# A change to a kernel

A Trainium2 kernel in Tile. Each change is traced through the code before it is run; then its result is given, and at the end why.

## The inputs

From the reference program:

~~~python
D_MODEL = 2048
BATCH = 1
SEQ = 256
DEPTH = 1
CHUNK = 64
MEM_LEN = 256
D_MIX = D_MODEL
D_POOL = D_MIX // 2
POOL_WINDOWS = (2, 4, 8, 16)
N_POOL_GROUPS = len(POOL_WINDOWS)
POOL_GROUP = D_POOL // N_POOL_GROUPS
D_GLA = D_MIX - D_POOL
GLA_HEADS = 4
GLA_DV = D_GLA // GLA_HEADS
GLA_DK = GLA_DV // 2
D_GLA_K = GLA_HEADS * GLA_DK
GLA_GATE_RANK = 16
GLA_GATE_TEMP = 16.0
XATTN_HEADS = 4
XATTN_HEAD_DIM = D_MODEL // XATTN_HEADS
D_FF = ((8 * D_MODEL // 3 + 255) // 256) * 256
RMS_EPS = 1e-6
IN_SPLITS = (D_POOL,
             D_POOL + D_GLA_K,
             D_POOL + 2 * D_GLA_K,
             D_POOL + 2 * D_GLA_K + D_GLA,
             D_POOL + 2 * D_GLA_K + 2 * D_GLA)
IN_COLS = D_POOL + 2 * D_GLA_K + 2 * D_GLA + GLA_GATE_RANK
kernel_name = "hymba_pool_gla_macaron_memxattn"
_drawn_inputs = setup_inputs
def setup_inputs(seed: int = 0) -> dict:
    key = jax.random.key(seed)
    ks = jax.random.split(key, 32)
    def dense(k, shape, fan_in):
        return jax.random.normal(k, shape, jnp.float32) * (fan_in ** -0.5)
    def gain(k, shape):
        return 1.0 + 0.02 * jax.random.normal(k, shape, jnp.float32)
    L = DEPTH
    return {
        "x": jax.random.normal(ks[0], (BATCH, SEQ, D_MODEL), jnp.float32),
        "mem": jax.random.normal(ks[1], (BATCH, MEM_LEN, D_MODEL), jnp.float32),
        "ffn1_norm": gain(ks[2], (L, D_MODEL)),
        "ffn1_w_gate": dense(ks[3], (L, D_MODEL, D_FF), D_MODEL),
        "ffn1_w_up": dense(ks[4], (L, D_MODEL, D_FF), D_MODEL),
        "ffn1_w_down": dense(ks[5], (L, D_FF, D_MODEL), D_FF),
        "mix_norm": gain(ks[6], (L, D_MODEL)),
        "w_in": dense(ks[7], (L, D_MODEL, IN_COLS), D_MODEL),
        "pool_w": dense(ks[8], (L, N_POOL_GROUPS, POOL_GROUP, POOL_GROUP), POOL_GROUP),
        "pool_scale": 1.0 + 0.1 * jax.random.normal(ks[9], (L, D_POOL), jnp.float32),
        "gla_w_a2": dense(ks[10], (L, GLA_GATE_RANK, D_GLA_K), GLA_GATE_RANK),
        "gla_b_a": 0.1 * jax.random.normal(ks[11], (L, D_GLA_K), jnp.float32),
        "gla_head_norm": gain(ks[12], (L, D_GLA)),
        "w_out": dense(ks[13], (L, D_MIX, D_MODEL), D_MIX),
        "xattn_norm": gain(ks[14], (L, D_MODEL)),
        "mem_norm": gain(ks[15], (L, D_MODEL)),
        "xattn_w_q": dense(ks[16], (L, D_MODEL, D_MODEL), D_MODEL),
        "xattn_w_kv": dense(ks[17], (L, D_MODEL, 2 * D_MODEL), D_MODEL),
        "xattn_w_o": dense(ks[18], (L, D_MODEL, D_MODEL), D_MODEL),
        "ffn2_norm": gain(ks[19], (L, D_MODEL)),
        "ffn2_w_gate": dense(ks[20], (L, D_MODEL, D_FF), D_MODEL),
        "ffn2_w_up": dense(ks[21], (L, D_MODEL, D_FF), D_MODEL),
        "ffn2_w_down": dense(ks[22], (L, D_FF, D_MODEL), D_FF),
        "final_norm": gain(ks[23], (D_MODEL,)),
    }
def setup_inputs(seed=0):
    import zlib
    import numpy as np
    out = dict(_drawn_inputs(seed))
    spreads = {}
    factors = {'ffn1_norm': 5.649,
     'mix_norm': 3.272,
     'gla_b_a': 3.692,
     'gla_head_norm': 8.0,
     'xattn_norm': 8.0,
     'mem_norm': 8.0,
     'ffn2_norm': 21.445,
     'final_norm': 8.263}
    for name, (base, spread) in spreads.items():
        noise = np.random.default_rng([zlib.crc32(name.encode()), seed]).standard_normal(out[name].shape)
        drawn = base * np.exp(spread * noise) if base else spread * noise
        out[name] = __import__('jax').numpy.asarray(drawn.astype(out[name].dtype))
    for name, factor in factors.items():
        out[name] = (out[name] * factor).astype(out[name].dtype)
    return out
~~~

## The kernel

This version passes the check below. Parts that the changes do not touch are left out, as marked.

~~~python
from contextlib import ExitStack
import concourse.bass as bass
import concourse.tile as tile
from concourse import mybir
from concourse.masks import make_identity
F32 = mybir.dt.float32
F32R = mybir.dt.float32r
AF = mybir.ActivationFunctionType
ALU = mybir.AluOpType
AX = mybir.AxisListType
PSUM = bass.MemoryType.PSUM
P = 128
D = 2048
S = 256
M = 256
FF = 5632
KT = D // P
NB = 512
CH = 64
H = 4
DK = 128
DV = 256
EPS = 1e-6
XHD = D // H
WINDOWS = (2, 4, 8, 16)
PAD = 16
G_FFN1, G_MIX, G_X, G_MEM, G_FFN2, G_PS, G_HN, G_BA, G_END = 0, 16, 32, 48, 64, 80, 88, 96, 100
class Stream:
    AHEAD = 2
    RAW = 3
    FIRST = 4
    def __init__(self):
        self.items = []
        self.units = []
        self.pending = []
    def _flush(self):
        due = [f for n, f in self.pending if n <= 0]
        self.pending = [(n, f) for n, f in self.pending if n > 0]
        self.items += [(None, f) for f in due]
# ... lines 40 to 52 stand in the diff
                continue
# ... lines 54 to 62 stand in the diff
    st = Stream()
    head = ctx.enter_context(tc.tile_pool(name="head", bufs=1))
    main = ctx.enter_context(tc.tile_pool(name="main", bufs=1))
    wpool = ctx.enter_context(tc.tile_pool(name="wpool", bufs=1))
    const = ctx.enter_context(tc.tile_pool(name="const", bufs=1))
    tmp = ctx.enter_context(tc.tile_pool(name="tmp", bufs=1))
    psum = ctx.enter_context(tc.tile_pool(name="psum", bufs=4, space=PSUM))
    scope = {"stack": None}
    def open_scope(name):
        def f():
            scope["stack"] = ExitStack()
            scope["pool"] = scope["stack"].enter_context(
                tc.tile_pool(name=name, bufs=1, reuse_waits="tile")
            )
        return f
    def close_scope():
        scope["stack"].close()
        scope["stack"] = None
    def ptile(name):
        return psum.tile([P, 2, NB], F32, tag="ps", name=name)
    def four(ps):
        return ps.rearrange("p a (b c) -> p (a b) c", c=S)
    cnt = [0]
    def uid(s):
# ... lines 87 to 95 stand in the diff
        for s in shape[1:]:
            n *= s
        t = pool.tile([shape[0], -(-n // LINE) * LINE], dt, tag=tag, name=name, bufs=bufs)[:, :n]
        if len(shape) == 3:
            t = t.rearrange("p (a b) -> p a b", b=shape[2])
        elif len(shape) == 4:
            t = t.rearrange("p (a b c) -> p a b c", b=shape[2], c=shape[3])
# ... lines 103 to 122 stand in the diff
    sums = ctl("sums", [P, 2])
    chain = ctl("chain", [P, 2, 8])
    X = main.tile([P, 2, D], F32, tag="X", name="X")
    xs = main.tile([P, KT, 2, S], F32R, tag="xs", name="xs")
# ... lines 127 to 129 left out
    def bc(r, n=2):
        return r.unsqueeze(1).to_broadcast([P, n, r.shape[1]])
    def f32(ap):
        return ap.bitcast(F32)
    def rsqrt(dst, sums, n, w):
        v, r = chain[:, 0, :w], chain[:, 1, :w]
        nc.vector.tensor_scalar(
            out=v, in0=sums, scalar1=0.25 / n, scalar2=0.25 * EPS, op0=ALU.mult, op1=ALU.add
# ... lines 138 to 140 left out
        if w == 1:
            nc.vector.tensor_scalar(
                out=v, in0=v, scalar1=dst, scalar2=r, op0=ALU.mult, op1=ALU.add
            )
        else:
            nc.vector.tensor_tensor(out=v, in0=v, in1=dst, op=ALU.mult)
# ... lines 147 to 153 stand in the diff
        nc.tensor.matmul(ps[:, t * P : (t + 1) * P], ones, d, start=True, stop=True)
    def split_scaled(dst, kt, src, scale):
        hi = nc.scalar.activation(dst[:, kt, 0, :], src, AF.Copy, scale=scale)
        nc.vector.scalar_tensor_tensor(
            out=dst[:, kt, 1, :], in0=src, scalar=scale, in1=f32(dst[:, kt, 0, :]),
            op0=ALU.mult, op1=ALU.subtract,
        )
        return hi
    def split(hi, lo, src):
        nc.scalar.copy(hi, src)
        nc.vector.tensor_tensor(out=lo, in0=src, in1=f32(hi), op=ALU.subtract)
    def split_pair(dst, kt, src):
        split(dst[:, kt : kt + 2, 0, :], dst[:, kt : kt + 2, 1, :], src)
    def row_squares(src, c):
# ... lines 168 to 174 stand in the diff
        if spread_too:
            diag["R"] = [diagonal(Rcol[:, t : t + 1]) for t in range(2)]
    def spread_norm():
# ... lines 178 to 183 stand in the diff
        nc.scalar.copy(c, ps[:, :, S:])
        nc.vector.tensor_tensor(out=dst, in0=ps[:, :, :S], in1=c, op=ALU.add)
        if scale is not None:
            nc.vector.tensor_tensor(out=dst, in0=dst, in1=bc(scale), op=ALU.mult)
    def block_a(srcs, act, evict, delays=(0, 1)):
        n_k = 4 * len(srcs)
        held = {}
        def unit(gi):
            def fn(wh, wl):
                if gi == 0:
                    held["ps"] = [ptile(uid("pa")) for _ in range(2)]
                wh, wl = (w.rearrange("p (k n) -> p k n", n=NB) for w in (wh, wl))
                for kk in range(4):
                    k = 4 * gi + kk
                    last = k == n_k - 1
                    a = act[:, k]
                    for n in range(4):
                        ps = held["ps"][n // 2][:, n % 2, :]
                        cols = slice(n * P, (n + 1) * P)
                        parts = [(ps, wh[:, kk, cols], a.rearrange("p a b -> p (a b)")),
                                 (ps[:, S:], wl[:, kk, cols], a[:, 0, :])]
                        if last:
                            parts.reverse()
                        for i, (o, w, x) in enumerate(parts):
                            nc.tensor.matmul(
                                o, w, x, start=k == 0 and i == 0, stop=last and i == 1
                            )
            return fn
        for gi, src in enumerate(srcs):
# ... lines 213 to 215 left out
    def products(ps, act, k, h, wh, wl, first, last):
        tok = slice(h * P, (h + 1) * P)
        parts = [(act[:, k, 0, tok], wh), (act[:, k, 0, tok], wl), (act[:, k, 1, tok], wh)]
        for i, (a, w) in enumerate(parts):
            nc.tensor.matmul(ps, a, w, start=first and i == 0, stop=last and i == 2)
    def block_t(srcs, act, evict, delays=(0, 0)):
        n_k = 2 * len(srcs)
        held = {}
        def unit(gi):
            def fn(wh, wl):
                if gi == 0:
                    held["ps"] = [ptile(uid("pt")) for _ in range(2)]
                wh, wl = (w.rearrange("p (k j n) -> p k j n", j=2, n=NB) for w in (wh, wl))
                for j in range(2):
                    for kk in range(2):
                        k = 2 * gi + kk
                        for h in range(2):
                            products(held["ps"][j][:, h, :], act, k, h, wh[:, kk, j], wl[:, kk, j],
                                     k == 0, k == n_k - 1)
            return fn
        for gi, src in enumerate(srcs):
# ... lines 237 to 242 stand in the diff
        def unit(gi):
            def fn(wh, wl):
                if gi == 0:
                    held["ps"] = ptile(uid("pb"))
                wh, wl = (w.rearrange("p (k n) -> p k n", n=NB) for w in (wh, wl))
                for kk in range(4):
                    k = 4 * gi + kk
                    for h in range(2):
                        products(held["ps"][:, h, :], act, k, h, wh[:, kk], wl[:, kk],
                                 k == 0, k == n_k - 1)
            return fn
        for gi, src in enumerate(srcs):
            st.unit(src, unit(gi))
        st.op(lambda: evict(held["ps"]), delay)
    def wload(dst, w, k0, n, n0, cols=NB):
# ... lines 258 to 260 left out
    def wblock(w, n0, k0=0, nk=KT):
        def src(k):
# ... lines 263 to 265 left out
    def wwide(w, n0, k0=0, nk=KT):
        def src(k):
            def load(raw):
                raw = raw.rearrange("p (k n) -> p k n", n=2 * NB)
                if len(loaded) < 3:
                    for kk in range(2):
                        parts = (0, NB) if not loaded else (0,)
                        for c in parts:
                            n = 2 * NB // len(parts)
                            wload(raw[:, kk : kk + 1, c : c + n], w, k + kk, 1, n0 + c, n)
                            next(first_loads, None)
                else:
                    wload(raw, w, k, 2, n0, 2 * NB)
                loaded.append(1)
            return load
        return [src(k0 + k) for k in range(0, nk, 2)]
    def wtwo(wa, wb, n0, k0=0, nk=KT):
        def src(k):
            def load(raw):
                raw = raw.rearrange("p (k j n) -> p k j n", j=2, n=NB)
                for j, w in enumerate((wa, wb)):
# ... lines 287 to 293 stand in the diff
        for name, at, n in names:
            queue.dma_start(t[at : at + n, :], I[name].rearrange("o (k p) -> (o k) p", p=P))
    def turn_gains(lo, hi):
        ps = ptile(uid("pgain"))
        nc.tensor.transpose(ps[:, 0, :P], rows["gain"], ident)
        nc.vector.tensor_copy(gains[:, lo:hi], ps[:, 0, lo:hi])
    def load_x(c):
        cols = slice(c * S, (c + 1) * S)
        nc.sync.dma_start(X[:, :, cols], I["x"][0].rearrange("(h p) d -> p h d", p=P)[:, :, cols])
# ... lines 303 to 307 left out
    def x_chunk(c):
        v = ptile(uid("px"))[:, 0, :].rearrange("p (a b) -> p a b", a=2)
        k = 2 * c
        for j in range(2):
            for h in range(2):
                nc.tensor.transpose(
                    v[:, j, h * P : (h + 1) * P], X[:, h, (k + j) * P : (k + j + 1) * P], ident
                )
        for j in range(2):
            rows["hi", c] = split_scaled(xs, k + j, v[:, j, :], gcol(G_FFN1 + k + j))
    def x_squares(c):
        with tc.issue_after(rows["hi", c].ins):
            row_squares([X[:, h, c * S : (c + 1) * S] for h in range(2)], c)
    def more_gains():
        gain_columns(
            [("mix_norm", G_MIX, 16), ("xattn_norm", G_X, 16), ("mem_norm", G_MEM, 16),
# ... lines 324 to 331 stand in the diff
            nc.vector.scalar_tensor_tensor(
                out=x, in0=ps, scalar=scale, in1=x, op0=ALU.mult, op1=ALU.add
            )
        return evict
    def fold(c, gain):
        v = four(ptile(uid("px")))
# ... lines 338 to 343 left out
        for j in range(4):
            split_scaled(xs, 4 * c + j, v[:, j, :], gcol(gain + 4 * c + j))
        for h in range(2):
            q = tmp.tile([P, NB], F32, tag="j", name=uid("j"), bufs=2)
# ... lines 348 to 350 left out
    def into_x(w, act, scale, gain=None, k0=0, nk=KT, spread_too=True):
        for b in range(2):
            block_t(wwide(w, b * 2 * NB, k0, nk), act, residual(scale, b))
            if gain is not None:
# ... lines 355 to 375 stand in the diff
            v = four(ptile(uid("ph")))
            for i in range(4):
                for h in range(2):
                    nc.tensor.transpose(
                        v[:, i, h * P : (h + 1) * P], g[:, h, i * P : (i + 1) * P], ident
                    )
            split(ys[:, k : k + 4, 0, :], ys[:, k : k + 4, 1, :], v)
# ... lines 383 to 395 stand in the diff
    st.op(lambda: turn_gains(0, G_MIX))
    for c in range(8):
        st.op(lambda c=c: x_chunk(c), c - 1)
    for c in range(8):
        st.op(lambda c=c: x_squares(c), 6)
    st.op(lambda: finish_norm(8, False), 7)
    st.op(more_gains, 8)
# ... lines 403 to 417 stand in the diff
        return t[:, : 2 * (S + PAD)].rearrange("p (a b) -> p a b", a=2)
    def as_four(t):
        return t[:, : 4 * S].rearrange("p (a b) -> p a b", a=4)
    def ev_pool(b):
        def evict(p, ps):
            g = 2 * b + p
            w = WINDOWS[g]
# ... lines 425 to 431 stand in the diff
                nc.vector.tensor_tensor(
                    out=dst[:, :, lo:L], in0=src[:, :, lo:L], in1=src[:, :, lo - n : L - n], op=ALU.add
                )
                src, dst, other, n = dst, other, dst, 2 * n
            nc.vector.scalar_tensor_tensor(
                out=src[:, :, PAD : PAD + w - 1], in0=src[:, :, PAD : PAD + w - 1], scalar=float(w),
                in1=bc(invc[:, : w - 1]), op0=ALU.mult, op1=ALU.mult,
            )
            nc.vector.scalar_tensor_tensor(
                out=src[:, :, PAD:], in0=src[:, :, PAD:], scalar=1.0 / w, in1=u[:, :, PAD:],
                op0=ALU.mult, op1=ALU.subtract,
            )
            split_pair(ys, 8 + 2 * g, src[:, :, PAD:])
# ... lines 445 to 450 left out
    def pool_unit(wh, wl):
        wh, wl = (w.rearrange("p (g t d) -> p g t d", g=4, t=2) for w in (wh, wl))
        for g in range(4):
            ps = ptile(uid("pp"))
            for dt in range(2):
                parts = [(w, ct, a) for ct in range(2) for w, a in ((wh, 0), (wl, 0), (wh, 1))]
# ... lines 457 to 470 left out
    def split_a(w, raw):
        src = raw[:, : KT * 16].rearrange("p (k c) -> p k c", c=16)
# ... lines 473 to 475 left out
    def a_unit(w):
        ps = mix["pa"] = ptile(uid("pa"))
        w = w.rearrange("p (k c) -> p k c", c=P)
        for k in range(KT):
            nc.tensor.matmul(
                ps[:, 0, :], w[:, k, :], xs[:, k].rearrange("p a b -> p (a b)"),
                start=k == 0, stop=k == KT - 1,
            )
    def ev_a():
        ps = mix["pa"]
        c = ctile()
# ... lines 487 to 498 stand in the diff
            nc.scalar.activation(z[:, h, :], v[:, h, :], AF.Identity, bias=gcol(G_BA + h))
        nc.scalar.activation(e, z, AF.Abs)
        nc.scalar.activation(e, e, AF.Exp, scale=-1.0)
        nc.scalar.activation(e, e, AF.Ln, bias=1.0)
        nc.vector.scalar_tensor_tensor(
            out=z, in0=z, scalar=0.0, in1=e, op0=ALU.min, op1=ALU.subtract
# ... lines 505 to 511 stand in the diff
        E = mt("E", [P, 4 * 4])
        nc.scalar.activation(E, ends.rearrange("p a b -> p (a b)"), AF.Exp, scale=1.0 / 16)
        nc.vector.tensor_tensor(
            out=e.rearrange("p h (c t) -> p (h c) t", t=CH),
            in0=ends.to_broadcast([P, 16, CH]),
# ... lines 517 to 523 stand in the diff
        nc.vector.tensor_tensor(out=F[:, 0, :], in0=Ev[:, :, 1], in1=Ev[:, :, 2], op=ALU.mult)
        nc.vector.tensor_tensor(out=F[:, 1, :], in0=Ev[:, :, 2], in1=Ev[:, :, 3], op=ALU.mult)
        nc.vector.tensor_tensor(out=F[:, 2, :], in0=F[:, 0, :], in1=Ev[:, :, 3], op=ALU.mult)
    def ev_q(p, ps):
        if p == 0:
            mt("q", [P, H, S])
# ... lines 530 to 536 stand in the diff
            mt("k", [P, H, S])
        k = mix["k"][:, 2 * p : 2 * p + 2, :]
        joined(ps, k)
        nc.vector.tensor_tensor(out=k, in0=k, in1=mix["e"][:, 2 * p : 2 * p + 2, :], op=ALU.mult)
    block_a(wblock(w_in, 0), xs, ev_pool(0))
    block_a(wblock(w_in, NB), xs, ev_pool(1))
    st.unit(load_a, a_unit, split_a)
    st.op(ev_a)
    st.op(decay, 2)
    block_a(wblock(w_in, 2 * NB), xs, ev_q)
# ... lines 547 to 549 left out
        st.op(lambda g=g: pool_out(g))
    def ev_v(b):
        def evict(ps):
            if b == 0:
                mt("v", [P, 2, 2 * NB])
                s = mt("ST", [P, 2, S])
                nc.gpsimd.memset(s[64:128, 0, 0:CH], 0.0)
                nc.gpsimd.memset(s[64:128, 1, 2 * CH : 3 * CH], 0.0)
            for h in range(2):
                nc.scalar.activation(
                    mix["v"][:, h, b * NB : (b + 1) * NB], ps[:, h, :], AF.Copy, scale=Rcol[:, h : h + 1]
                )
# ... lines 562 to 567 left out
        at = (0, 3 * CH, 5 * CH)
# ... lines 569 to 576 left out
        ps = ptile(uid("pq"))
# ... lines 578 to 607 left out
    def head_norms(b):
# ... lines 609 to 618 left out
        mix["diag"] = [diagonal(r[:, i : i + 1]) for i in range(4)]
    def head_scale(b):
        ps = ptile(uid("ps"))
        for i in range(4):
            spread(ps[:, i // 2, :], i % 2, mix["diag"][i])
        for i in range(2):
            oz = mix["oz", b][:, 2 * i : 2 * i + 2, :]
            nc.vector.tensor_tensor(out=oz, in0=oz, in1=bc(ps[:, i, :S]), op=ALU.mult)
    def ev_g(b):
# ... lines 628 to 634 stand in the diff
                    out=t[:, vt, :], in0=mix["oz", b][:, 2 * p + vt, :], scalar=gcol(G_HN + 2 * h + vt),
                    in1=t[:, vt, :], op0=ALU.mult, op1=ALU.mult,
                )
            split_pair(ys, 8 + 2 * h, t)
        return evict
    for b in range(2):
        block_b(wblock(w_in, (4 + b) * NB), xs, ev_v(b))
# ... lines 642 to 646 left out
        st.op(lambda b=b: head_norms(b), 4)
        st.op(lambda b=b: head_scale(b), 5)
# ... lines 649 to 668 left out
    def mem_fold(c):
        v = four(ptile(uid("tm")))
        for j in range(4):
            for h in range(2):
                nc.tensor.transpose(
                    v[:, j, h * P : (h + 1) * P],
                    xa[f"mem{h}"][:, c * NB + j * P : c * NB + (j + 1) * P], ident,
                )
        for j in range(4):
            split_scaled(xs, 4 * c + j, v[:, j, :], gcol(G_MEM + 4 * c + j))
    st.op(mem_in, 2)
    st.op(mem_norm, 6)
    into_x(I["w_out"][0], ys, 1.0, G_X)
    w_q, w_kv, w_o = I["xattn_w_q"][0], I["xattn_w_kv"][0], I["xattn_w_o"][0]
# ... lines 683 to 689 stand in the diff
        if p == 0:
            xt("K", [P, 4, 2, M], F32R, tag="kv", bufs=2)
        t = ttile()
        joined(ps, t)
        split_pair(xa["K"], 2 * p, t)
    def ev_V(ps):
        V = xt("V", [P, 2, 2, XHD], F32R, tag="kv", bufs=2)
        split(V[:, :, 0, :], V[:, :, 1, :], ps)
    def logits(h):
        ps = ptile(uid("pl"))
        for t in range(2):
            tok = slice(t * P, (t + 1) * P)
            parts = [(d, a, b) for d in range(4) for a, b in ((0, 0), (0, 1), (1, 0))]
# ... lines 703 to 707 left out
        scale = XHD ** -0.5
# ... lines 709 to 721 left out
        ps = ptile(uid("pt"))
# ... lines 723 to 725 left out
                    ps[:, mtile, t * P : (t + 1) * P], xa["P"][:, t, mtile * P : (mtile + 1) * P], ident
# ... lines 727 to 729 left out
    def values(h):
        for p in range(2):
            ps = ptile(uid("pv"))
            for d in range(2):
                col = slice((2 * p + d) * P, (2 * p + d + 1) * P)
                parts = [(m, a, b) for m in range(2) for a, b in ((0, 0), (0, 1), (1, 0))]
# ... lines 736 to 741 left out
    for h in range(H):
        if h == H - 1:
            for c in range(4):
                st.op(lambda c=c: mem_fold(c), c + 2)
        block_a(wblock(w_q, h * NB), xs, ev_Q(h))
    for h in range(H):
        block_a(wblock(w_kv, h * NB), xs, ev_K)
        st.op(lambda h=h: logits(h), 2)
        st.op(lambda h=h: probs(h), 3)
# ... lines 751 to 761 stand in the diff
            down_end(wd, k0, nk)
        else:
            into_x(wd, ys, 0.5, None, k0, nk)
    def down_end(wd, k0, nk):
        acc_ps, kept = {}, []
        def mm(b, k, h, wh, wl):
            wh, wl = (w.rearrange("p (k j n) -> p k j n", j=2, n=NB) for w in (wh, wl))
            for j in range(2):
                nb = 2 * b + j
                if nb not in acc_ps:
# ... lines 772 to 775 left out
                if k == nk - 2:
                    end_evict(nb, h)
        def unit(b, k):
            def fn(wh, wl):
                for h in range(2):
                    mm(b, k, h, wh, wl)
            return fn
        def end_unit(b):
            def fn(wh, wl):
                kept.append((wh, wl))
                mm(b, nk - 2, 0, wh, wl)
# ... lines 787 to 794 stand in the diff
            )
            nc.scalar.activation(o, xn, AF.Square, accum_out=ss[:, h, nb : nb + 1])
            if nb < 3 or h == 0:
                nc.gpsimd.tensor_tensor(out=o, in0=xn, in1=fin["gB"][:, cols], op=ALU.mult)
        def row_factor(h):
            nc.vector.tensor_reduce(out=sums[:, h : h + 1], in_=ss[:, h, :4], axis=AX.X, op=ALU.add)
            rsqrt(Rcol[:, h : h + 1], sums[:, h : h + 1], D, 1)
        def finish(h, c, engine=None):
            cols = slice(c * NB, (c + 1) * NB)
            x, o, r = fin[c][:, h, :], X[:, h, cols], Rcol[:, h : h + 1]
            if h == 1 and c == 3:
                nc.vector.scalar_tensor_tensor(
                    out=o, in0=o, scalar=r, in1=fin["gB"][:, cols], op0=ALU.mult, op1=ALU.mult
                )
            elif engine is nc.scalar:
                nc.scalar.activation(o, x, AF.Copy, scale=r)
            else:
                nc.vector.tensor_scalar_mul(o, x, r)
            nc.sync.dma_start(out[0, h * P : (h + 1) * P, cols], o)
        def second_half():
            row_factor(0)
            finish(0, 0, nc.scalar)
            finish(0, 3)
            mm(0, nk - 2, 1, *kept[0])
            finish(0, 1, nc.scalar)
            finish(0, 2)
            mm(1, nk - 2, 1, *kept[1])
            row_factor(1)
            for c in range(4):
                finish(1, c, nc.scalar if c == 1 else None)
        def ready_sqrt():
            tc.keep_in_program_order(nc.scalar.activation(sums, Rcol, AF.Sqrt))
        st.op(ready_sqrt, 8)
        for b in range(2):
            for i, src in enumerate(wwide(wd, b * 2 * NB, k0, nk - 2)):
                st.unit(src, unit(b, 2 * i))
        for b in range(2):
# ... lines 832 to 864 stand in the diff
        'ffn2_w_up', 'ffn2_w_down', 'final_norm']
_OUT = (1, S, D)
def program(shapes):
    import concourse.bacc as _bacc
# ... lines 869 to 884 left out
~~~

## The check

Each version is built for the chip and then run in the instruction-level simulator with its race detector on. The run must end, and the outputs must be finite and agree with the reference within bounds. A version can fail by a data race, a semaphore race, a deadlock, NaN or inf, wrong values, a read of memory that it has not written, or a refusal by the build. The simulator fills memory that was never written with NaN and refuses most reads of bytes that still belong to an earlier tile. Tile gives a tile its slot at its first write; tiles of one tag take their slots in the order in which the code first writes them, while other ready work may be reordered; a deadlock over slots is found when the kernel is built.

## Change 1, to the kernel above

~~~diff
--- before.py
+++ after.py
@@ -40,13 +40,13 @@
     def op(self, f, after=0):
         self.pending.append((after, f))
         self._flush()
-    def unit(self, load, f, split=None):
+    def unit(self, load, f, split=None, prepare=None):
         self.items.append((len(self.units), f))
-        self.units.append((load, split))
+        self.units.append((load, split, prepare))
         self.pending = [(n - 1, h) for n, h in self.pending]
         self._flush()
-    def emit(self, load, split):
-        done, w = -1, {}
+    def emit(self, load, prepare, split):
+        done, w, late = -1, {}, []
         for u, f in self.items:
             if u is None:
                 f()
@@ -54,9 +54,20 @@
             ahead = 1 if u < self.FIRST else self.AHEAD
             while done < min(u + ahead, len(self.units) - 1):
                 done += 1
-                w[done] = split(done, self.units[done][1])
-                if done + self.RAW < len(self.units):
-                    load(done + self.RAW)
+                while late:
+                    late.pop(0)()
+                if done + 1 < len(self.units):
+                    prepare(done + 1, self.units[done + 1][2])
+                w[done], rest = split(done, self.units[done][1])
+                def finish(done=done, rest=rest):
+                    if rest:
+                        rest()
+                    if done + self.RAW < len(self.units):
+                        load(done + self.RAW)
+                if rest:
+                    late.append(finish)
+                else:
+                    finish()
             f(*w.pop(u))
 def build(ctx, tc, I, out):
     nc = tc.nc
@@ -87,9 +98,9 @@
         cnt[0] += 1
         return f"{s}{cnt[0]}"
     def ctile():
-        return tmp.tile([P, 2, S], F32, tag="c", name=uid("c"), bufs=2)
+        return scope["pool"].tile([P, 2, S], F32, tag="c", name=uid("c"), bufs=2)
     def ttile():
-        return tmp.tile([P, 2, S], F32, tag="t", name=uid("t"), bufs=3)
+        return scope["pool"].tile([P, 2, S], F32, tag="t", name=uid("t"), bufs=3)
     LINE = 32
     def whole_lines(pool, shape, dt, tag, name, bufs=1):
         n = 1
@@ -103,20 +114,14 @@
         return t
     def ctl(name, shape):
         return whole_lines(const, shape, F32, name, name)
-    ident = head.tile([P, 480], F32, tag="ident", name="ident")[:, :P]
+    ident = head.tile([P, P], F32, tag="ident", name="ident")
     make_identity(nc, ident)
     ones = const.tile([P, P], F32, tag="ones", name="ones")
     nc.vector.memset(ones, 1.0)
     invc = ctl("invc", [P, PAD])
     for t in range(PAD):
         nc.gpsimd.memset(invc[:, t : t + 1], 1.0 / (t + 1))
-    keep = const.tile([P, S], F32, tag="keep", name="keep")
-    nc.gpsimd.memset(keep, 1.0)
-    for c in range(S // CH):
-        nc.gpsimd.memset(keep[:, c * CH : c * CH + 1], 0.0)
     gains = ctl("gains", [P, G_END])
-    wa2 = const.tile([32, H * DK], F32, tag="wa2", name="wa2")
-    R = const.tile([P, S], F32, tag="R", name="R")
     Rcol = ctl("Rcol", [P, 2])
     Rm = ctl("Rm", [P, 2])
     ss = ctl("ss", [P, 2, 8])
@@ -147,7 +152,7 @@
             nc.vector.tensor_tensor(out=v, in0=v, in1=r, op=ALU.add)
         nc.vector.reciprocal(out=dst, in_=v)
     def diagonal(col):
-        d = tmp.tile([P, P], F32, tag="diag", name=uid("diag"), bufs=4)
+        d = scope["pool"].tile([P, P], F32, tag="diag", name=uid("diag"), bufs=4)
         nc.vector.tensor_scalar_mul(d, ident, col)
         return d
     def spread(ps, t, d):
@@ -168,7 +173,7 @@
         for h in range(2):
             j = tmp.tile([P, S], F32, tag="j", name=uid("j"), bufs=2)
             nc.scalar.activation(j, src[h], AF.Square, accum_out=ss[:, h, c : c + 1])
-    diag = {}
+    diag, rows = {}, {}
     def finish_norm(n, spread_too=True):
         nc.vector.tensor_reduce(out=sums, in_=ss[:, :, :n], axis=AX.X, op=ALU.add)
         rsqrt(Rcol, sums, D, 2)
@@ -178,6 +183,7 @@
         ps = ptile(uid("ps"))
         for t in range(2):
             spread(ps[:, 0, :], t, diag["R"][t])
+        R = rows["R"] = scope["pool"].tile([P, S], F32, tag="R", name=uid("R"))
         nc.vector.tensor_copy(R, ps[:, 0, :S])
     def joined(ps, dst, scale=None):
         c = ctile()
@@ -237,6 +243,115 @@
             st.unit(src, unit(gi))
         for j in range(2):
             st.op(lambda j=j: evict(j, held["ps"][j]), delays[j])
+    def part_sums(act, ext, i, g):
+        t = scope["pool"].tile([P, 4 * NB], F32, tag="T", name=uid("T"))
+        a = t[:, :NB].rearrange("p (k s) -> p k s", k=2)
+        e = t[:, NB : 2 * NB].rearrange("p (n s) -> p n s", n=4)
+        nc.vector.tensor_tensor(
+            out=a, in0=f32(act[:, 2 * g : 2 * g + 2, 0, :]), in1=f32(act[:, 2 * g : 2 * g + 2, 1, :]),
+            op=ALU.add,
+        )
+        a11, a21, a12, a22 = (a[:, k, h * P : (h + 1) * P] for k in range(2) for h in range(2))
+        nc.vector.tensor_tensor(out=e[:, 3], in0=a11, in1=a21, op=ALU.subtract)
+        nc.vector.tensor_tensor(out=e[:, 1], in0=a22, in1=a21, op=ALU.subtract)
+        nc.vector.scalar_tensor_tensor(
+            out=e[:, 2], in0=e[:, 1], scalar=-1.0, in1=a11, op0=ALU.mult, op1=ALU.subtract
+        )
+        nc.vector.tensor_tensor(out=e[:, 0], in0=a12, in1=e[:, 2], op=ALU.add)
+        split(ext[:, i, 0], ext[:, i, 1], e)
+    def add_weights(u, raw):
+        t = scope["pool"].tile([P, 4 * NB], F32, tag="T", name=f"T{u}")
+        w = raw.rearrange("p (b n) -> p b n", n=NB)
+        v = t.rearrange("p (b n) -> p b n", n=NB)
+        nc.vector.tensor_tensor(
+            out=v[:, 0:2], in0=w[:, 1:3], in1=w[:, 0:1].to_broadcast([P, 2, NB]), op=ALU.add
+        )
+        nc.vector.tensor_tensor(out=v[:, 2], in0=v[:, 0], in1=w[:, 2], op=ALU.add)
+        nc.vector.tensor_tensor(out=v[:, 3], in0=v[:, 2], in1=w[:, 3], op=ALU.add)
+        return t
+    def split_seven(u, raw, t):
+        th, tl = (
+            wpool.tile([P, 4 * NB], F32R, tag=n, name=f"{n}{u}", bufs=st.AHEAD + 1)
+            for n in ("wh", "wl")
+        )
+        split(th, tl, t)
+        parts = [x.rearrange("p (b n) -> p b n", n=NB) for x in (th, tl)]
+        def rest():
+            r = [scope["pool"].tile([P, 3 * NB], F32R, tag=n, name=f"{n}{u}") for n in ("xh", "xl")]
+            split(*r, raw[:, NB:])
+            parts.extend(x.rearrange("p (b n) -> p b n", n=NB) for x in r)
+        return [parts], rest
+    def seven(banks, act, ext, i, g, first, later, weights):
+        th, tl, rh, rl = weights
+        k0, k1, lo, hi = 2 * g, 2 * g + 1, slice(0, P), slice(P, S)
+        a11, a12, a22 = ([act[:, k, p, t] for p in range(2)] for k, t in ((k0, lo), (k1, lo), (k1, hi)))
+        n4, n1, s2, s3 = ([ext[:, i, p, n] for p in range(2)] for n in range(4))
+        table = {
+            "P1": (a11, rh[:, 0], rl[:, 0]), "P3": (n4, rh[:, 1], rl[:, 1]),
+            "P2": (a12, rh[:, 2], rl[:, 2]), "P5": (n1, th[:, 0], tl[:, 0]),
+            "P7": (s3, th[:, 1], tl[:, 1]), "P6": (s2, th[:, 2], tl[:, 2]),
+            "P4": (a22, th[:, 3], tl[:, 3]),
+        }
+        order = ("P1", "P7", "P5", "P6", "P2", "P3", "P4") if first else (
+            "P1", "P2", "P3", "P7", "P5", "P6", "P4")
+        for n in order:
+            (a, b), wh, wl = table[n]
+            for j, (x, w) in enumerate(((a, wh), (a, wl), (b, wh))):
+                nc.tensor.matmul(
+                    banks[n], x, w, start=first and j == 0,
+                    stop=not later and n in ("P1", "P5", "P6", "P7") and j == 2,
+                )
+    def block_s(srcs, act, ext, pairs, evict, delays=(0, 0)):
+        held, n = {}, len(srcs)
+        def open_banks():
+            a, b, c, d = (ptile(uid("pt")) for _ in range(4))
+            held["ps"] = (d, c)
+            held["parts"] = (a, b)
+            held["banks"] = {
+                "P1": a[:, 0], "P6": a[:, 1], "P7": b[:, 0], "P5": b[:, 1],
+                "P2": c[:, 0], "P4": c[:, 1], "P3": d[:, 0],
+            }
+        def unit_s(g):
+            def fn(weights):
+                if g == pairs[0]:
+                    open_banks()
+                seven(held["banks"], act, ext, pairs.index(g), g, g == pairs[0], g != pairs[-1],
+                      weights)
+            return fn
+        def unit_p(g):
+            def fn(wh, wl):
+                wh, wl = (w.rearrange("p (k j n) -> p k j n", j=2, n=NB) for w in (wh, wl))
+                for j in (1, 0):
+                    for h in range(2):
+                        for kk in range(2):
+                            fresh = (j, h) == (0, 1) and g == min(set(range(n)) - set(pairs)) and kk == 0
+                            products(held["ps"][j][:, h, :], act, 2 * g + kk, h, wh[:, kk, j],
+                                     wl[:, kk, j], fresh, g == n - 1 and kk == 1)
+            return fn
+        def combine():
+            e = held["e"] = scope["pool"].tile([P, 4, NB], F32, tag="sg", name=uid("sg"), bufs=2)
+            a, b = held["parts"]
+            nc.scalar.copy(e[:, 0], a[:, 0])
+            nc.vector.tensor_tensor(out=e[:, 3], in0=a[:, 1], in1=e[:, 0], op=ALU.add)
+            nc.vector.tensor_tensor(
+                out=e[:, 1:3], in0=b, in1=e[:, 3:4].to_broadcast([P, 2, NB]), op=ALU.add
+            )
+            nc.vector.tensor_tensor(out=e[:, 3], in0=b[:, 1], in1=e[:, 1], op=ALU.add)
+        def join(j):
+            e = held["e"][:, 0:2] if j else held["e"][:, 2:4]
+            nc.vector.tensor_tensor(
+                out=e, in0=held["ps"][j], in1=e, op=ALU.add if j else ALU.subtract
+            )
+            evict(j, e)
+        for g, src in enumerate(srcs):
+            if g in pairs:
+                st.unit(src, unit_s(g), split_seven, add_weights)
+                if g == pairs[-1]:
+                    st.op(combine)
+            else:
+                st.unit(src, unit_p(g))
+        for j in (1, 0):
+            st.op(lambda j=j: join(j), delays[j])
     def block_b(srcs, act, evict, delay=0):
         n_k = 4 * len(srcs)
         held = {}
@@ -287,7 +402,6 @@
                     wload(raw[:, :, j, :], w, k, 2, n0)
             return load
         return [src(k0 + k) for k in range(0, nk, 2)]
-    rows = {}
     def gain_columns(names, queue):
         t = rows["gain"] = scope["pool"].tile([P, P], F32, tag="gain", name=uid("gain"), bufs=2)
         nc.vector.memset(t, 0.0)
@@ -324,8 +438,6 @@
              ("ffn2_norm", G_FFN2, 16), ("pool_scale", G_PS, 8), ("gla_head_norm", G_HN, 8),
              ("gla_b_a", G_BA, 4)], nc.sync,
         )
-        for i in range(2):
-            nc.sync.dma_start(wa2[16 * i : 16 * i + 16, :], I["gla_w_a2"][0])
     def residual(scale, b):
         def evict(j, ps):
             x = X[:, :, (2 * b + j) * NB : (2 * b + j + 1) * NB]
@@ -355,21 +467,39 @@
                 for j in range(2):
                     st.op(lambda c=2 * b + j: fold(c, gain), 1)
         if gain is not None:
-            st.op(lambda: finish_norm(4, spread_too), 1)
+            st.op(lambda: finish_norm(4, spread_too), 2)
             if spread_too:
-                st.op(spread_norm, 2)
+                st.op(spread_norm, 3)
     FF_PARTS = ((0, 4), (4, 4), (8, 3))
+    PAIRS = (0, 2, 4)
+    def pair_sums(g, delay):
+        def f():
+            if g == PAIRS[0]:
+                rows["xe"] = scope["pool"].tile(
+                    [P, len(PAIRS), 2, 4, P], F32R, tag="xe", name=uid("xe")
+                )
+            part_sums(xs, rows["xe"], PAIRS.index(g), g)
+        st.op(f, delay)
+    class Ext:
+        def __getitem__(self, i):
+            return rows["xe"][i]
     def ffn(wg, wu, wd, down):
         gate = {}
-        def ev_gate(j, ps):
-            g = gate[j] = scope["pool"].tile([P, 2, NB], F32, tag="sg", name=uid("sg"), bufs=4)
+        def hidden():
+            e = scope["pool"].tile([P, 4, NB], F32, tag="sg", name=uid("sg"), bufs=2)
+            return {0: e[:, 2:4], 1: e[:, 0:2]}
+        def ev_gate(j, c, fresh):
+            if fresh and fresh == 1 + j:
+                gate["new"] = hidden()
+            g = gate["new"][j] if fresh else c
+            gate[j] = g
             for h in range(2):
-                nc.scalar.activation(g[:, h, :], ps[:, h, :], AF.Silu, scale=Rcol[:, h : h + 1])
-        def ev_up(j, ps):
+                nc.scalar.activation(g[:, h, :], c[:, h, :], AF.Silu, scale=Rcol[:, h : h + 1])
+        def ev_up(j, c):
             g = gate[j]
             for h in range(2):
                 nc.vector.scalar_tensor_tensor(
-                    out=g[:, h, :], in0=ps[:, h, :], scalar=Rcol[:, h : h + 1], in1=g[:, h, :],
+                    out=g[:, h, :], in0=c[:, h, :], scalar=Rcol[:, h : h + 1], in1=g[:, h, :],
                     op0=ALU.mult, op1=ALU.mult,
                 )
         def turn(g, k):
@@ -383,13 +513,22 @@
         for lo, n in FF_PARTS:
             for b in range(0, n - 1, 2):
                 n0 = (lo + b) * NB
-                block_t(wwide(wg, n0), xs, ev_gate)
-                block_t(wwide(wu, n0), xs, ev_up)
+                if lo == b == 0:
+                    block_t(wwide(wg, n0), xs, lambda j, ps: ev_gate(j, ps, 1))
+                else:
+                    block_s(wwide(wg, n0), xs, Ext(), PAIRS, lambda j, c: ev_gate(j, c, 0))
+                block_s(wwide(wu, n0), xs, Ext(), PAIRS, ev_up)
+                held = {}
+                st.op(lambda held=held: held.update(gate))
+                wait = PAIRS[-1] + 2 if b + 2 < n - 1 else 1
                 for j in range(2):
-                    st.op(lambda j=j, b=b: turn(gate[j], 4 * (b + j)), 1)
+                    st.op(lambda j=j, b=b, held=held: turn(held[j], 4 * (b + j)), wait)
             if n % 2:
                 def both(j, ps):
-                    (ev_up if j else ev_gate)(0, ps)
+                    if j:
+                        ev_up(0, ps)
+                    else:
+                        ev_gate(0, ps, 1)
                 block_t(wtwo(wg, wu, (lo + n - 1) * NB), xs, both)
                 st.op(lambda n=n: turn(gate[0], 4 * (n - 1)), 1)
             down(wd, 4 * lo, 4 * n, lo + n == FF // NB)
@@ -403,15 +542,26 @@
     st.op(lambda: turn_gains(G_MIX, G_END), 20)
     def down_first(wd, k0, nk, last):
         into_x(wd, ys, 0.5, G_MIX if last else None, k0, nk)
+    for g in PAIRS:
+        pair_sums(g, 5)
     ffn(I["ffn1_w_gate"][0], I["ffn1_w_up"][0], I["ffn1_w_down"][0], down_first)
-    st.op(close_scope, 2)
-    st.op(open_scope("s_mix"), 2)
+    st.op(close_scope, 1)
+    st.op(open_scope("s_mix"), 1)
     w_in = I["w_in"][0]
     mix = {}
     def mt(name, shape, tag=None, bufs=1):
         t = whole_lines(scope["pool"], shape, F32, tag or name, uid(name), bufs)
         mix[name] = t
         return t
+    def mixer_constants():
+        keep = mt("keep", [P, S])
+        nc.gpsimd.memset(keep, 1.0)
+        for c in range(S // CH):
+            nc.gpsimd.memset(keep[:, c * CH : c * CH + 1], 0.0)
+        wa2 = mt("wa2", [32, H * DK])
+        for i in range(2):
+            nc.sync.dma_start(wa2[16 * i : 16 * i + 16, :], I["gla_w_a2"][0])
+    st.op(mixer_constants, 2)
     def m4():
         return scope["pool"].tile([P, 2 * 2 * (S + PAD)], F32, tag="m4", name=uid("m4"), bufs=3)
     def as_pad(t):
@@ -425,7 +575,7 @@
             u, s0, s1 = (as_pad(m4()) for _ in range(3))
             L = S + PAD
             nc.gpsimd.memset(u[:, :, :PAD], 0.0)
-            joined(ps, u[:, :, PAD:], R)
+            joined(ps, u[:, :, PAD:], rows["R"])
             src, dst, other, n = u, s0, s1, 1
             while n < w:
                 lo = 2 * n - 1
@@ -487,12 +637,12 @@
         t = mt("aT", [32, S])
         nc.scalar.copy(c[:32, 0, :], ps[:32, 0, S:])
         nc.vector.tensor_tensor(out=t, in0=ps[:32, 0, :S], in1=c[:32, 0, :], op=ALU.add)
-        nc.vector.tensor_tensor(out=t, in0=t, in1=R[:32, :], op=ALU.mult)
+        nc.vector.tensor_tensor(out=t, in0=t, in1=rows["R"][:32, :], op=ALU.mult)
     def decay():
         v = four(ptile(uid("pz")))
         for h in range(H):
             nc.tensor.matmul(
-                v[:, h, :], wa2[:, h * DK : (h + 1) * DK], mix["aT"], start=True, stop=True
+                v[:, h, :], mix["wa2"][:, h * DK : (h + 1) * DK], mix["aT"], start=True, stop=True
             )
         z, e, cum = (as_four(m4()) for _ in range(3))
         for h in range(H):
@@ -505,7 +655,7 @@
         )
         for h in range(H):
             nc.vector.tensor_tensor_scan(
-                out=cum[:, h, :], data0=keep, data1=z[:, h, :], initial=0.0,
+                out=cum[:, h, :], data0=mix["keep"], data1=z[:, h, :], initial=0.0,
                 op0=ALU.mult, op1=ALU.add,
             )
         ends = cum.rearrange("p h (c t) -> p (h c) t", t=CH)[:, :, CH - 1 : CH]
@@ -517,7 +667,7 @@
             in1=cum.rearrange("p h (c t) -> p (h c) t", t=CH), op=ALU.subtract,
         )
         nc.scalar.activation(e, e, AF.Exp, scale=1.0 / 16)
-        nc.gpsimd.tensor_tensor(out=e, in0=e, in1=bc(R, H), op=ALU.mult)
+        nc.gpsimd.tensor_tensor(out=e, in0=e, in1=bc(rows["R"], H), op=ALU.mult)
         mix["e"] = e
         Ev = E.rearrange("p (h c) -> p h c", c=4)
         F = mt("F", [P, 3, 4])
@@ -530,7 +680,7 @@
         q = mix["q"][:, 2 * p : 2 * p + 2, :]
         joined(ps, q)
         nc.vector.scalar_tensor_tensor(
-            out=q, in0=q, scalar=DK ** -0.5, in1=bc(R), op0=ALU.mult, op1=ALU.mult
+            out=q, in0=q, scalar=DK ** -0.5, in1=bc(rows["R"]), op0=ALU.mult, op1=ALU.mult
         )
     def ev_k(p, ps):
         if p == 0:
@@ -628,7 +778,7 @@
         def evict(p, ps):
             h = 2 * b + p
             t = ttile()
-            joined(ps, t, R)
+            joined(ps, t, rows["R"])
             nc.scalar.activation(t, t, AF.Silu)
             for vt in range(2):
                 nc.vector.scalar_tensor_tensor(
@@ -683,7 +833,7 @@
     def ev_Q(h):
         def evict(p, ps):
             t = ttile()
-            joined(ps, t, R)
+            joined(ps, t, rows["R"])
             split_pair(ys, 4 * h + 2 * p, t)
         return evict
     def ev_K(p, ps):
@@ -751,11 +901,11 @@
         block_b(wblock(w_kv, D + h * NB), xs, ev_V)
         st.op(lambda h=h: values(h), 1)
     into_x(w_o, ys, 1.0, G_FFN2, spread_too=False)
-    st.op(close_scope, 2)
-    st.op(open_scope("s_ffn2"), 2)
+    st.op(close_scope, 1)
+    st.op(open_scope("s_ffn2"), 1)
     fin = {}
     def last_gain():
-        fin["gB"] = scope["pool"].tile([P, D], F32, tag="gB", name="gB")
+        fin["gB"] = scope["pool"].tile([P, D], F32, tag="T", name="gB")
         nc.sync.dma_start(fin["gB"], I["final_norm"].partition_broadcast(P))
     def down_last(wd, k0, nk, last):
         if last:
@@ -787,8 +937,9 @@
             return fn
         def end_evict(nb, h):
             cols = slice(nb * NB, (nb + 1) * NB)
-            if h == 0:
-                fin[nb] = scope["pool"].tile([P, 2, NB], F32, tag="sg", name=uid("O"), bufs=4)
+            if h == 0 and nb % 2 == 0:
+                e = scope["pool"].tile([P, 4, NB], F32, tag="sg", name=uid("O"), bufs=2)
+                fin[nb], fin[nb + 1] = e[:, 0:2], e[:, 2:4]
             xn, o = X[:, h, cols], fin[nb][:, h, :]
             nc.vector.scalar_tensor_tensor(
                 out=xn, in0=acc_ps[nb][:, h, :], scalar=0.5, in1=xn, op0=ALU.mult, op1=ALU.add
@@ -832,33 +983,40 @@
             st.unit(wwide(wd, b * 2 * NB, k0 + nk - 2, 2)[0], end_unit(b))
         st.op(second_half)
     st.op(last_gain, 20)
+    for n, g in enumerate(PAIRS):
+        pair_sums(g, 3 + n)
     ffn(I["ffn2_w_gate"][0], I["ffn2_w_up"][0], I["ffn2_w_down"][0], down_last)
     st.op(close_scope)
-    raws = {}
+    raws, summed = {}, {}
+    def prepare(u, f):
+        if f:
+            summed[u] = f(u, raws[u])
     def load(u):
         raws[u] = wpool.tile([P, 4 * NB], F32, tag="raw", name=f"raw{u}", bufs=st.RAW)
         st.units[u][0](raws[u])
     def split_unit(u, own):
         raw = raws.pop(u)
+        if own is split_seven:
+            return split_seven(u, raw, summed.pop(u))
         parts = [
             wpool.tile([P, 4 * NB], F32R, tag=t, name=f"{t}{u}", bufs=st.AHEAD + 1)
             for t in (("wh",) if own else ("wh", "wl"))
         ]
         if own:
             own(parts[0], raw)
-            return parts
+            return parts, None
         hi, lo = parts
         step = {0: NB, 1: 2 * NB, 2: 2 * NB}.get(u, 4 * NB)
         for c in range(0, 4 * NB, step):
             part = slice(c, c + step)
             split(hi[:, part], lo[:, part], raw[:, part])
-        return hi, lo
+        return (hi, lo), None
     open_scope("s_ffn1")()
     load_x(0)
     gain_columns([("ffn1_norm", G_FFN1, 16)], nc.scalar)
     for u in range(st.RAW):
         load(u)
-    st.emit(load, split_unit)
+    st.emit(load, prepare, split_unit)
 _INS = ['x', 'mem', 'ffn1_norm', 'ffn1_w_gate', 'ffn1_w_up', 'ffn1_w_down', 'mix_norm', 'w_in',
         'pool_w', 'pool_scale', 'gla_w_a2', 'gla_b_a', 'gla_head_norm', 'w_out', 'xattn_norm',
         'mem_norm', 'xattn_w_q', 'xattn_w_kv', 'xattn_w_o', 'ffn2_norm', 'ffn2_w_gate',
~~~

### Trace

1. The hunks in order.
 - `Stream.unit/emit`: adds `prepare` and a `late` list; touches the order of split and load.
 - `ctile`, `ttile`, `diagonal`: move from `tmp` to `scope["pool"]`.
 - `ident` shrinks to [P, P]; `keep`, `wa2` and `R` leave `const`.
 - `spread_norm`: makes `rows["R"]`, tag "R".
 - New `part_sums`, `add_weights` (tag "T", one buffer), `split_seven` ("wh", "wl", "xh", "xl"), `seven`, `block_s` (four PSUM tiles, tag "sg" with 2 buffers).
 - `into_x`: `finish_norm` delay 1 to 2, `spread_norm` 2 to 3.
 - `ffn`: gate and up mostly use `block_s`; `hidden`, the `held` snapshot, `turn` delay.
 - Scope switches at delay 1; `mixer_constants` at 2; reads of `R` become `rows["R"]`.
 - `last_gain`: `gB` gets `tag="T"` in place of its own tag. `end_evict`: [P, 4, NB] tiles of "sg".
 - Loader: `prepare`, `split_unit` returning pairs.

2. Algebra of `seven`. A `wwide` raw tile holds four blocks B11, B12, B21, B22. `add_weights` gives v0 = B11+B12, v1 = B11+B21, v2 = v0+B21, v3 = v2+B22. `raw[:, NB:]` gives rh = B12, B21, B22. `part_sums` gives e1 = a22-a21, e2 = a21-a22-a11, e0 = a12+e2, e3 = a11-a21.
 C12 = P2+P1 = a12·B22+a11·B12, correct. C22 = P4+P7+P6+P1: the a11 terms cancel, a21 leaves B12, a22 leaves B22, correct. C11 = P3-(P5+P6+P1): leaves a12·B21+a11·B11, correct. C21 = -(P5+P7+P6+P1): leaves a21·B11+a22·B21, correct.
 `combine` forms e0 = P1, e1 = P7+P6+P1, e2 = P5+P6+P1, e3 = P5+P7+P6+P1; `join` uses 0:2 with add on `c` and 2:4 with subtract on `d`. These match.

3. PSUM flags. Seven products open seven separate 2 KiB banks, each with `start=first and j == 0`. The eighth, `d[:, 1]`, is opened by `fresh`, true at g = 1, (j, h) = (0, 1), kk = 0. P1, P5, P6, P7 stop at g = 4; the others stop at g = 7. Per the Trainium skill's PSUM page, `first_mm` clears the whole bank's bits, and no two groups share a bank here, so no group is disturbed.

4. PSUM slots. `block_s` takes all 4 slots (2 banks each). Does a `turn` ask for a fifth while they are held? With `wait = PAIRS[-1] + 2` = 6 the turns come after g = 5; `combine` comes right after g = 4 and is the last reader of `a` and `b`. Two turns, two freed slots. Closed by `if g == pairs[-1]: st.op(combine)`.

5. "sg" with two 8 KiB slots. Block b = 0: gate tile 1, up `combine` tile 2. The next gate's `combine` needs tile 3: tile 2 is finished by `ev_up`. The next up needs tile 4: tile 1 is finished by the turns at g = 5 of the gate block. The `held.update(gate)` snapshot is taken before `gate[j]` is replaced. No cycle.

6. Stream order. For a pair unit u, `rest` fills `parts` when u+1 is split, and `f(u)` follows after the split of u+2, so four weights exist at the unpacking. `load(done + RAW)` is delayed by one step only; `prepare(done + 1)` then finds its raw tile loaded. "xh" with one buffer: the next pair's `rest` runs while u+1 is being served, after `f(u)` was emitted. Closed.

7. Scopes and `R`. Is `diagonal` used after its pool closed? After the first following unit the folds run, then close and open; `finish_norm` comes at 2, `spread_norm` at 3, both in the new scope. The first `ev_pool` or `ev_Q` comes after four units of a `block_a`, so `rows["R"]` is written before. `wa2` and `keep` are written at 2, `decay` is far later. Closed for the printed lines; those between the mixer and attention are left out.

8. Space in `s_ffn1`, in bytes per partition. wpool 9 × 8192 = 73728. X 16384, xs 32768, `ys` taken as 32768 (its lines are left out). ident 512; const 512+128+512+5×128 = 1792; "j" 2 × 2048 = 4096. Sum 162048. Scope: gain 1024, xe 12288, T 8192, xh+xl 12288, sg 16384 = 50176. Total 212224 against about 212,800. It fits by about 600. `s_ffn2` has no gain tile and `gB` adds nothing by sharing T.

9. That sharing is the next question: can `gB` hold the only T slot? `open_scope` sets `bufs=1` and the T calls give no `bufs`, so there is one slot. `gB` lives from its DMA until `end_evict` and `finish` read `fin["gB"][:, cols]` at the end of ffn2. No T tile may therefore be needed after `gB` is written and before those reads.
 `st.op(last_gain, 20)` stands at build level, before `ffn(I["ffn2_w_gate"]...)`. Counting ffn2 units from 1: gate `block_t` 1-8, up `block_s` 9-16, gate `block_s` for b = 2 is 17-24, its up `block_s` 25-32. `last_gain` is emitted after unit 20.

10. Which T tiles precede it? When unit 20 is served, `done` has reached 22 and `prepare` 23. The pairs of this block are units 17, 19, 21, so all three have their T tile already. The next pair is unit 25 (g = 0 of up), prepared when unit 22 is served. `add_weights(25, ...)` thus first writes a T tile after `gB`'s DMA in code order. More follow at 27 and 29, and in parts (4, 4) and (8, 3).

11. Could the scheduler write unit 25's T before `gB`? Tiles of one tag are first written in code order, so no. Unit 25's T waits until `gB` is released, which needs its last reader. That reader takes `acc_ps` of the final down part; each `xn` update also follows the `residual` updates of X from the earlier parts, which read `ys` made by `turn` from the up product containing unit 25. Unit 25 itself needs the T tile through `split(th, tl, t)`. The later units' weight tiles are also queued behind it. The chain closes: T of unit 25 waits for `gB`, `gB`'s readers wait for unit 25. The delay 20 was harmless with a tag of its own; with tag "T" it is too early.

12. Remaining places. `end_evict` takes two "sg" tiles for four column blocks: nb = 0 and nb = 2 at h = 0, the other halves fill `fin[nb + 1]`; earlier sg tiles are consumed by `ev_up` or by turns. New operands: `combine` and `join` each take one PSUM input and one SBUF input on VectorE, which the PSUM page allows; nothing new on GpSimd touches PSUM.

13. Weighing: algebra, PSUM, sg slots and visible space hold. The one fault is certain on every schedule: a single slot held by `gB` across later `add_weights`. The forecast is a slot deadlock found when the kernel is built, before any simulation. The left-out lines carry a small risk of some other refusal.

Verdict before the run: it deadlocks (chance of passing: 4 in 100).

### Result

The version deadlocked.

~~~text
DeadlockException: Deadlock detected!
Tile raw273_10625 (needed by I-10626, InstDMACopy from kernel.py::373) is waiting for a slot of tag 'raw' of pool 'wpool' (bufs=3); all of that tag's slots are held by raw270_10477, raw271_10509, raw272_10545.
Tile T270_10537 (needed by I-10538, InstTensorTensor from kernel.py::266) is waiting for a slot of tag 'T' of pool 's_ffn2' (bufs=1); all of that tag's slots are held by gB_10503.
Tile xh272_10696 (needed by I-10698, InstTensorCopy from kernel.py::168) is waiting for a slot of tag 'xh' of pool 's_ffn2' (bufs=1); all of that tag's slots are held by xh270_10621.
If the tiles on a line above must be live at the same time, raise bufs= for their tag or give some of them another tag.
  line 1040, in kernel: nc = program({name: arrays[f"in_{name}"].shape for name in _INS})
  line 1033, in program: with tile.TileContext(nc, schedule_with_timeline_sim=True) as tc, ExitStack() as ctx:
~~~

## Trying a fix

Steps 9 to 11 found this. `gB_10503` holds the only "T" slot of `s_ffn2`; `T270_10537` is the T of step 10's unit 25. The `raw` and `xh` waits follow from it. `last_gain` must move behind the last `add_weights`, yet precede `end_evict`.

~~~diff
--- before.py
+++ after.py
@@ -910,4 +910,5 @@
     def down_last(wd, k0, nk, last):
         if last:
+            st.op(last_gain)
             down_end(wd, k0, nk)
         else:
@@ -983,5 +984,4 @@
             st.unit(wwide(wd, b * 2 * NB, k0 + nk - 2, 2)[0], end_unit(b))
         st.op(second_half)
-    st.op(last_gain, 20)
     for n, g in enumerate(PAIRS):
         pair_sums(g, 3 + n)
~~~

In ffn2 the last pair unit is 109, prepared as unit 106 is served. `down_last` now queues `gB` after unit 120, and its first reader comes with unit 131. No T tile follows, so the slot cycle is gone. `gB` keeps its shared slot, so space is unchanged. The remaining risk is a fault in the later ffn2 parts or in the values, which the deadlock hid; the "sg" and PSUM counts hold there, so a pass is likely. Chance of passing: 85 in 100.

The patched version passed the check.

The run confirms that the patched version builds and passes in the simulator; it was not run on a chip. The forecast's units 106, 109, 120 and 131 agree with a recount. The patch cures the fault: the shared slot stays, and no T tile is first written after `gB`. It gives up the early load of `gB`, which now follows the T tiles of part (8, 3). Its two hunks were tested only together.

## Why change 1 failed

Tiles of one tag are first written in code order, as the section on the check says, and a slot is freed only once every access to its tile is done. On a one-slot tag, a long-lived tile therefore has to come after every tile of that tag on which its own readers depend. Before the change `gB` had a tag of its own, so the delay in `st.op(last_gain, 20)` was free.

On a chip. The build stops while the instructions are being ordered, so no program exists and nothing reaches a chip.

The trace in hindsight. Steps 9 to 11 decided it. The message shows the T tile waiting for the slot that `gB` holds; the way from that tile to the readers of `gB` is step 11's reading of the code. By step 10's count the first T tile after `gB` in code order is that of unit 25; as the tag keeps code order, the waiting tile is that one, although the message prints only a global number.

Step 8 assumed the size of `ys`, and steps 7 and 8 rested partly on left-out lines. The patched version keeps those allocations and builds, which settles whether they fit, though not step 8's exact sum. Its pass also supports, for the simulator, the algebra, PSUM flags and slot counts of steps 2 to 5.

To carry over. When a long-lived tile is moved onto a one-slot tag shared with a recurring tile, count the units at which it is first written and last read, and check that no other tile of that tag on which its reads depend, directly or through other waits, is first written between them. A tile between them on which no such read depends only waits for the slot.
